# A change to a kernel

A Trainium2 kernel in Tile for eight cores. Each change is traced through the code before it is run; then its result is given, and at the end why.

## The inputs

From the reference program:

~~~python
D_MODEL = 1024
BATCH = 1
SEQ = 1024
DEPTH = 1
HEAD_DIM = 64
CONV_CH = 256
CONV_WIDTH = 31
N_Q_HEADS = 12
N_KV_HEADS = 4
Q_PER_KV = N_Q_HEADS // N_KV_HEADS
NSA_WIDTH = N_Q_HEADS * HEAD_DIM
MIX_WIDTH = CONV_CH + NSA_WIDTH
KV_WIDTH = N_KV_HEADS * HEAD_DIM
CMP_LEN = 32
CMP_STRIDE = 16
CMP_HIDDEN = 256
SEL_BLOCK = 64
SEL_TOPK = 8
WINDOW = 512
Q_BLOCK = 64
N_BRANCH = 3
FORCED_BONUS = 1000.0
D_FF = -(-8 * D_MODEL // (3 * 256)) * 256
IN_COLS = 2 * CONV_CH + NSA_WIDTH + 6 * KV_WIDTH + N_BRANCH * N_Q_HEADS
EPS = 1e-6
kernel_name = "hymba_conformer_nsa_alibi_trunk"
_drawn_inputs = setup_float32
def setup_float32(seed: int = 0) -> dict:
    key = jax.random.key(0)
    ks = jax.random.split(key, 20)
    f32 = jnp.float32
    def nrm(k, shape, scale):
        return jax.random.normal(k, shape, f32) * scale
    return {
        "x": nrm(ks[0], (BATCH, SEQ, D_MODEL), 1.0),
        "attn_norm": 1.0 + nrm(ks[1], (DEPTH, D_MODEL), 0.05),
        "w_in": nrm(ks[2], (DEPTH, D_MODEL, IN_COLS), D_MODEL ** -0.5),
        "conv_w": nrm(ks[3], (DEPTH, CONV_WIDTH, CONV_CH), CONV_WIDTH ** -0.5),
        "conv_b": nrm(ks[4], (DEPTH, CONV_CH), 0.01),
        "conv_ln_g": 1.0 + nrm(ks[5], (DEPTH, CONV_CH), 0.05),
        "conv_ln_b": nrm(ks[6], (DEPTH, CONV_CH), 0.01),
        "cmp_k_pe": nrm(ks[7], (DEPTH, CMP_LEN, HEAD_DIM), 0.1),
        "cmp_k_w1": nrm(ks[8], (DEPTH, CMP_LEN, HEAD_DIM, CMP_HIDDEN), (CMP_LEN * HEAD_DIM) ** -0.5),
        "cmp_k_w2": nrm(ks[9], (DEPTH, CMP_HIDDEN, HEAD_DIM), CMP_HIDDEN ** -0.5),
        "cmp_v_pe": nrm(ks[10], (DEPTH, CMP_LEN, HEAD_DIM), 0.1),
        "cmp_v_w1": nrm(ks[11], (DEPTH, CMP_LEN, HEAD_DIM, CMP_HIDDEN), (CMP_LEN * HEAD_DIM) ** -0.5),
        "cmp_v_w2": nrm(ks[12], (DEPTH, CMP_HIDDEN, HEAD_DIM), CMP_HIDDEN ** -0.5),
        "w_out": nrm(ks[13], (DEPTH, MIX_WIDTH, D_MODEL), MIX_WIDTH ** -0.5),
        "ffn_norm": 1.0 + nrm(ks[14], (DEPTH, D_MODEL), 0.05),
        "w_gate_up": nrm(ks[15], (DEPTH, D_MODEL, 2 * D_FF), D_MODEL ** -0.5),
        "w_down": nrm(ks[16], (DEPTH, D_FF, D_MODEL), D_FF ** -0.5),
        "final_norm": 1.0 + nrm(ks[17], (D_MODEL,), 0.05),
    }
def setup_float32(seed=0):
    import zlib
    import numpy as np
    out = dict(_drawn_inputs(seed))
    spreads = {}
    factors = {'conv_b': 8.0,
     'conv_ln_g': 2.922,
     'conv_ln_b': 21.595,
     'cmp_k_pe': 38.743,
     'cmp_v_pe': 2.899}
    for name, (base, spread) in spreads.items():
        noise = np.random.default_rng([zlib.crc32(name.encode()), seed]).standard_normal(out[name].shape)
        drawn = base * np.exp(spread * noise) if base else spread * noise
        out[name] = jnp.asarray(drawn.astype(out[name].dtype))
    for name, factor in factors.items():
        out[name] = (out[name] * factor).astype(out[name].dtype)
    return out
def setup_inputs():
    return {k: jnp.asarray(v).astype(jnp.bfloat16) for k, v in setup_float32(0).items()}
~~~

## The kernel

This version passes the check below. Lines that stand in the diff are not repeated here, as marked.

~~~python
import math
import numpy as np
import ml_dtypes
from concourse import mybir
import concourse.bass as bass
A = mybir.AluOpType
AF = mybir.ActivationFunctionType
AX = mybir.AxisListType
BF = mybir.dt.bfloat16
F32 = mybir.dt.float32
P = 128
D = 1024
DFF = 2816
NEG = -1e30
G8 = [list(range(8))]
NHC = 22
NCH = 11
def input_shard_spec():
    return {
        "cmp_k_w1": (None, None, None, "hbm"),
        "cmp_v_w1": (None, None, None, "hbm"),
        "cmp_k_w2": (None, "hbm", None),
        "cmp_v_w2": (None, "hbm", None),
    }
def _slopes():
    def p2(m):
        s = 2.0 ** (-8.0 / m)
        return [s ** (i + 1) for i in range(m)]
    return np.asarray(p2(8) + p2(16)[0::2][:4], dtype=np.float32)
def _bf(a):
    return np.ascontiguousarray(np.asarray(a, dtype=np.float32).astype(ml_dtypes.bfloat16))
def _tables():
    sl = _slopes().reshape(4, 3)
    hi = sl.astype(ml_dtypes.bfloat16).astype(np.float32)
    lo = sl - hi
    tq = np.zeros((4, 16, 4, 3, 128), np.float32)
# ... lines 37 to 43 stand in the diff
            kt = a - 1 + h
            if kt >= 0:
                for b in range(2):
                    tk[h, 2 * kt + b, a, :, b * 64:(b + 1) * 64] = 1.0
            else:
                tk[h, 20, a] = NEG
            tk[h, 16, a] = 128.0 * kt
            tk[h, 17, a] = 128.0 * kt
# ... lines 52 to 58 stand in the diff
    q = np.arange(128)[:, None]
    k = np.arange(128)[None, :]
    caus = np.where(k <= q, 0.0, NEG)
    edge = np.where(k > q, 0.0, NEG)
    t128 = np.zeros((128, 128 + 256 + 768), np.float32)
    t128[:, :128] = np.eye(128)
    t128[:, 128:256] = caus
    t128[:, 256:384] = edge
    t128[:, 384:768] = np.tile(caus.T, (1, 3))
    t128[:, 768:] = np.tile(edge.T, (1, 3))
    th = np.zeros((2, 128, 4 * 64 + 2 * 16), np.float32)
    n = np.arange(64)[None, :]
    jb = np.arange(16)[None, :]
    for h in range(2):
        for i in range(4):
            t = 128 * (h + 2 * i) + np.arange(128)[:, None]
            th[h, :, i * 64:(i + 1) * 64] = np.where((16 * n + 31 <= t) & (n < 63), 0.0, NEG)
            if i >= 2:
                cur = t // 64
                f = np.where((jb == 0) | (jb == cur) | (jb == cur - 1), 1000.0, 0.0)
                f = np.where(jb <= cur, f, NEG)
# ... lines 80 to 86 stand in the diff
    out = outs[0]
    T = {k: nc.inline_tensor(v, name="tbl_" + k) for k, v in _tables().items()}
    V, S, PE, SY, GP = nc.vector, nc.scalar, nc.tensor, nc.sync, nc.gpsimd
    sy_pid = SY.partition_id()
    sy_half = sy_pid % 2
    sy_g = (sy_pid >> 1).with_bounds(min_val=0, max_val=3)
    v_pid = V.partition_id()
    v_half = v_pid % 2
    v_g2 = (v_pid >> 1).with_bounds(min_val=0, max_val=3) * 2
    x2d = ins["x"][0]
    win = ins["w_in"][0]
    from contextlib import ExitStack
    es = ExitStack()
    with es:
        cst = es.enter_context(tc.sbuf_pool(name="cst", bufs=1))
        ps = es.enter_context(tc.psum_pool(name="ps", bufs=1))
        def s1(shape, dt=F32):
            return ps.tile(shape, dt, name="s1", tag="s1", bufs=2, padded_shape=None)
        def s2(shape, dt=F32):
            return ps.tile(shape, dt, name="s2", tag="s2", bufs=2)
        def trp(shape, dt=BF):
            return ps.tile(shape, dt, name="trp", tag="trp", bufs=1)
# ... lines 109 to 118 stand in the diff
        th = cst.tile([P, 288], BF, name="th")
        ident = t128[:, 0:128]
        mQ = t128[:, 128:384].rearrange("p (m k) -> p m k", m=2)
        mT = t128[:, 384:1152].rearrange("p (m k) -> p m k", m=2)
        xo = cst.tile([P, D], BF, name="xo")
        colsrc = cst.tile([114, 128], BF, name="colsrc")
        cols = cst.tile([P, 114], F32, name="cols")
        mixT = cst.tile([P, 8, 128], BF, name="mixT")
        gfin = cst.tile([P, D], BF, name="gfin")
        p1 = tc.sbuf_pool(name="p1", bufs=1)
        p1p = p1.__enter__()
        xh = p1p.tile([32, D], BF, name="xh")
        wA = p1p.tile([P, 8, 512], BF, name="wA")
        w1 = p1p.tile([P, 2, 16, 128], BF, name="w1")
        wB = p1p.tile([P, 8, 512], BF, name="wB")
        wQ = p1p.tile([P, 8, 768], BF, name="wQ")
        wV = p1p.tile([P, 8, 548], BF, name="wV")
        wC = p1p.tile([P, 8, 512], BF, name="wC")
        w2 = p1p.tile([P, 2, 64], BF, name="w2")
        hm = p1p.tile([32, 1], F32, name="hm")
        cb = p1p.tile([1, 256], BF, name="cb")
# ... lines 140 to 157 stand in the diff
        for i, nm in enumerate(("cmp_k_w2", "cmp_v_w2")):
            SY.dma_start(out=w2[:, i], in_=ins[nm][0])
        wload(wB[:, :, 0:256], 1792, 2048)
        wload(wB[:, :, 256:512], 2304, 2560)
        for kk in range(4):
            SY.dma_start(out=wQ[:, kk * 2:kk * 2 + 2],
                         in_=win[kk * 256:(kk + 1) * 256, 512:1280].rearrange("(k p) f -> p k f", p=P))
        wload(wV[:, :, 0:256], 2048, 2304)
        wload(wV[:, :, 256:548], 2560, 2852)
# ... lines 167 to 177 stand in the diff
        for kk in range(2):
            SY.dma_start(out=wC[:, kk * 4:kk * 4 + 4],
                         in_=win[kk * 512:(kk + 1) * 512, 0:512].rearrange("(k p) f -> p k f", p=P))
        later = []
        for kk in range(4):
            later.append(SY.dma_start(out=wout[:, 2 * kk:2 * kk + 2],
                                      in_=ins["w_out"][0][kk * 256:(kk + 1) * 256].rearrange("(k p) f -> p k f", p=P)))
        later.append(SY.dma_start(out=gfin[:], in_=ins["final_norm"][None, :].to_broadcast([P, D])))
        def wgu_load(t, c):
            for u in range(2):
                later.append(SY.dma_start(out=t[:, :, u],
                             in_=ins["w_gate_up"][0][:, u * DFF + c * 256:u * DFF + (c + 1) * 256]
                             .rearrange("(k p) f -> p k f", p=P)))
        for c in range(NA):
            wgu_load(wguA[c], c)
        def dep(after, before, why):
            tc.add_manual_dep(after.ins, before.ins.name,
# ... lines 195 to 208 stand in the diff
        h = p1p.tile([P, D], BF, name="h")
        hh = p1p.tile([32, D], BF, name="hh")
        hT = p1p.tile([P, 8, 160], BF, name="hT")
        S.activation(sq[:], xo[:], AF.Square, accum_out=ss[:, 0:1])
        rstd_of(rs[:, 0:1], ss[:, 0:1], P, 1.0 / D)
        V.tensor_scalar(h[:], xo[:], rs[:, 0:1], None, A.mult)
        tp = trp([P, 114])
        PE.transpose(tp[:], colsrc[:], ident[0:114, 0:114])
        V.tensor_copy(cols[:], tp[:])
        tp = trp([P, 8, 128])
        for k in range(8):
            PE.transpose(tp[:, k], h[:, k * 128:(k + 1) * 128], ident)
        V.tensor_tensor(hT[:, :, 32:160], tp[:], cols[:, 0:8].unsqueeze(2).to_broadcast([P, 8, 128]), A.mult)
        def hTo(k):
            return hT[:, k, 32:160]
        sC = p1p.tile([P, 8, 2, 64], BF, name="sC")
        sK = p1p.tile([64, 8, 2, 128], BF, name="sK")
        sQ = p1p.tile([64, 8, 3, 128], BF, name="sQ")
        sV = p1p.tile([P, 8, 137], BF, name="sV")
        rC = p1p.tile([P, 2, 8, 64], BF, name="rC")
        rK = p1p.tile([64, 9, 2, 128], BF, name="rK")
        rQ = p1p.tile([64, 8, 3, 128], BF, name="rQ")
        rV = p1p.tile([P, 9, 137], BF, name="rV")
        GP.memset(rK[:, 0:1], 0.0)
        GP.memset(rV[:, 0:1], 0.0)
        def a2a(dst, src, pat, stream, **kw):
            with tc.collective(replica_groups=G8, shared_outs=[dst], sems=1, stream=stream) as cc:
                (recv,) = cc.sems
                inc = cc.remote_dma_broadcast_einops(dst, src, remote_sem=recv, **{kw.get("kind", "rearrange"): pat})
                cc.wait_inc(recv, inc, acquire=[dst])
        pc = s1([P, 4, 128])
        for t in range(4):
            for k in range(8):
                PE.matmul(pc[:, t], wA[:, k, t * 128:(t + 1) * 128], hTo(k), start=(k == 0), stop=(k == 7))
        sCv = sC[:].rearrange("p (t g h) k u -> p t g h k u", t=2, g=2)
        pcv = pc[:].rearrange("p (k t) (u two) -> p k t u two", k=2, two=2)
        n = 0
        for kind in range(2):
            for gh in range(2):
                for par in range(2):
                    src = pcv[gh * 64:(gh + 1) * 64, kind, :, :, par].unsqueeze(2).to_broadcast([64, 2, 2, 64])
                    dst = sCv[par * 64:(par + 1) * 64, :, gh, :, kind, :]
                    if n % 2 == 0:
                        V.tensor_copy(dst, src)
                    else:
                        S.copy(dst, src)
                    n += 1
        a2a(rC[:], sC[:], "R p S k u -> S p k R u", "c")
        pk = s1([P, 4, 128])
        for t in range(4):
            for k in range(8):
                PE.matmul(pk[:, t], wB[:, k, t * 128:(t + 1) * 128], hTo(k), start=(k == 0), stop=(k == 7))
        sKv = sK[:].rearrange("p (t g h) b u -> p t g h b u", t=2, g=2)
        pkv = pk[:].rearrange("p (b t) u -> p b t u", b=2)
        n = 0
        for b in range(2):
            for gh in range(2):
                src = pkv[gh * 64:(gh + 1) * 64, b].unsqueeze(2).to_broadcast([64, 2, 2, 128])
                dst = sKv[:, :, gh, :, b, :]
                if n % 2 == 0:
                    V.tensor_copy(dst, src)
                else:
                    S.copy(dst, src)
                n += 1
        a2a(rK[:, 1:9], sK[:], "R p S b u -> S p R b u", "k")
        pq = s2([P, 6, 128])
        for t in range(6):
            for k in range(8):
                PE.matmul(pq[:, t], wQ[:, k, t * 128:(t + 1) * 128], hTo(k), start=(k == 0), stop=(k == 7))
        sQv = sQ[:].rearrange("p (g h) r u -> p g h r u", h=2)
        for hd in range(12):
            src = pq[(hd % 2) * 64:(hd % 2) * 64 + 64, hd // 2].unsqueeze(1).to_broadcast([64, 2, 128])
            dst = sQv[:, hd // 3, :, hd % 3, :]
            if hd % 2 == 0:
                V.tensor_scalar(dst, src, 0.125, None, A.mult)
# ... lines 284 to 289 stand in the diff
            PE.matmul(pv_[:], hTo(k), wV[:, k, 0:512], start=(k == 0), stop=(k == 7))
        for k in range(8):
            PE.matmul(pg[:], hTo(k), wV[:, k, 512:548], start=(k == 0), stop=(k == 7))
        sVv = sV[:].rearrange("p (g h) f -> p g h f", h=2)
        for b in range(2):
            src = pv_[:, b * 256:(b + 1) * 256].rearrange("p (g f) -> p g f", g=4).unsqueeze(2).to_broadcast([P, 4, 2, 64])
            (V.tensor_copy if b == 0 else S.copy)(sVv[:, :, :, b * 64:(b + 1) * 64], src)
# ... lines 297 to 354 stand in the diff
        GP.memset(ss[:, 1:2], 1.0)
        S.activation(sq[0:32], xh[:], AF.Square, accum_out=ss[0:32, 1:2])
        rstd_of(rs[0:32, 1:2], ss[0:32, 1:2], 32, 1.0 / D)
        V.tensor_scalar(hh[:], xh[:], rs[0:32, 1:2], hm[:, 0:1], A.mult, A.mult)
        tp = trp([P, 8, 32])
        for k in range(8):
            PE.transpose(tp[:, k], hh[:, k * 128:(k + 1) * 128], ident[0:32, 0:32])
        V.tensor_tensor(hT[:, :, 0:32], tp[:], cols[:, 0:8].unsqueeze(2).to_broadcast([P, 8, 32]), A.mult)
        yT = p1p.tile([P, 2, 160], BF, name="yT")
        ev = p1p.tile([P, 2, 160], F32, name="ev")
        pu = s1([P, 2, 160])
        pw = s1([P, 2, 160])
        for t in range(4):
# ... lines 368 to 377 stand in the diff
            for k in range(31):
                PE.matmul(o_, yT[:, ct, 2 + k:130 + k], diag[:, ct, k], start=(k == 0), stop=False)
            PE.matmul(o_, onesr[:], cb[:, ct * 128:(ct + 1) * 128], start=False, stop=True)
        bst = p1p.tile([P, 6], F32, name="bst")
        mv = p1p.tile([P, 2], F32, name="mv")
        crs = p1p.tile([P, 1], F32, name="crs")
        V.bn_stats(bst[:], pcv_[:])
        V.bn_aggr(mv[:], bst[:])
        rstd_of(crs[:], mv[:, 1:2], P, 1.0)
        yn = p1p.tile([P, 256], BF, name="yn")
        V.tensor_scalar(yn[:], pcv_[:], mv[:, 0:1], crs[:, 0:1], A.subtract, A.mult)
# ... lines 389 to 402 stand in the diff
                        rKC[:, bass.ds(v_g2 + 1, 1), 64:128].rearrange("p a f -> p (a f)"), A.add)
        p1.__exit__(None, None, None)
        for x in later:
            dep(x, last_al, "bulk loads after the first exchanges")
        p2p = es.enter_context(tc.sbuf_pool(name="p2", bufs=1, reuse_waits="tile"))
        wdn = p2p.tile([P, NHC, 1024], BF, name="wdn")
        wguB = [p2p.tile([P, 8, 2, 256], BF, name=f"wgu{c}") for c in range(NA, NCH)]
        wgu = wguA + wguB
        atc = tc.sbuf_pool(name="at", bufs=1)
        at = atc.__enter__()
        NB = 7
        for c in range(NA, NB):
            wgu_load(wgu[c], c)
        later.clear()
        for c in range(NB, NCH):
            wgu_load(wgu[c], c)
        for c in range(11):
            later.append(SY.dma_start(out=wdn[:, 2 * c:2 * c + 2],
                         in_=ins["w_down"][0][c * 256:(c + 1) * 256, :].rearrange("(k p) f -> p k f", p=P)))
        acc = at.tile([P, 4, 192], F32, name="acc")
        sO = at.tile([P, 8, 192], BF, name="sO")
        pT = {}
        def tiles_of(br, i):
            return list(range(0 if br == 0 else max(0, 2 * i - 3), 2 * i + 2))
        def pass1(br, i):
            tl = tiles_of(br, i)
            nchk = (len(tl) + 3) // 4
            mx = at.tile([P, 3, 2], F32, name="mx", tag="mx", bufs=3)
            for r in range(3):
                for c in range(nchk):
                    sub = tl[c * 4:c * 4 + 4]
                    pt = s1([P, 512])
# ... lines 435 to 446 stand in the diff
                m1 = m1[:]
            else:
                m1 = mx[:, :, 0]
# ... lines 450 to 473 stand in the diff
            tl = tiles_of(br, i)
            pt_ = pT[(br, i)]
            po = ps.tile([P, 3, 65], F32, name="po", tag="po", bufs=1)
            for r in range(3):
# ... lines 478 to 483 stand in the diff
            dst = acc[:, i].rearrange("p (r f) -> p r f", r=3)
            if br == 1:
                V.tensor_tensor(dst, po[:, :, 0:64], cf[:].unsqueeze(2).to_broadcast([P, 3, 64]), A.mult)
            else:
                tmp = at.tile([P, 192], F32, name="tmpo", tag="tmpo", bufs=2)
                V.tensor_tensor(tmp[:].rearrange("p (r f) -> p r f", r=3), po[:, :, 0:64],
                                cf[:].unsqueeze(2).to_broadcast([P, 3, 64]), A.mult)
                sOv = sO[:].rearrange("p (i h) f -> p i h f", h=2)
                GP.tensor_tensor(sOv[:, i, 0], tmp[:], acc[:, i], A.add)
                GP.tensor_copy(sOv[:, i, 1], sOv[:, i, 0])
        def cmp_scores():
            sc = s2([P, 2, 512])
# ... lines 496 to 502 stand in the diff
            scv = sc[:, :, 0:384].rearrange("p a (b n) -> p a b n", n=64)
            cm = at.tile([P, 12], F32, name="cm")
            cmv = cm[:].rearrange("p (a b) -> p a b", a=2)
            V.tensor_reduce(cmv, scv, AX.X, A.max)
            V.tensor_scalar(cm[:], cm[:], -1e20, None, A.max)
            pcs = at.tile([P, 12, 64], F32, name="pcs")
            pcsv = pcs[:].rearrange("p (a b) n -> p a b n", a=2)
            V.tensor_tensor(pcsv, scv, cmv.unsqueeze(3).to_broadcast([P, 2, 6, 64]), A.subtract)
            S.activation(pcs[:], pcs[:], AF.Exp)
            cs = at.tile([P, 12], F32, name="cs")
            V.tensor_reduce(cs[:], pcs[:], AX.X, A.add)
            V.tensor_scalar(cs[:], cs[:], 1e-30, None, A.max)
            V.reciprocal(cs[:], cs[:])
            V.tensor_tensor(pcs[:], pcs[:], cs[:].unsqueeze(2).to_broadcast([P, 12, 64]), A.mult)
            pcb = at.tile([P, 12, 64], BF, name="pcb")
            GP.tensor_copy(pcb[:], pcs[:])
            pv4 = pcs[:].rearrange("p (i r) n -> p i r n", r=3)
            ph = at.tile([P, 2, 64], F32, name="ph")
            V.tensor_tensor(ph[:], pv4[:, 2:4, 0], pv4[:, 2:4, 1], A.add)
            V.tensor_tensor(ph[:], ph[:], pv4[:, 2:4, 2], A.add)
            imp = at.tile([P, 2, 16], F32, name="imp")
            V.tensor_reduce(imp[:], ph[:].rearrange("p i (j e) -> p i j e", e=4), AX.X, A.add)
            V.tensor_tensor(imp[:, :, 1:16], imp[:, :, 1:16], ph[:, :, 3:60:4], A.add)
            V.tensor_tensor(imp[:], imp[:], th[:, 256:288].rearrange("p (i j) -> p i j", i=2), A.add)
            t8 = at.tile([P, 2, 8], F32, name="t8")
            rep = at.tile([P, 2, 16], F32, name="rep")
            sb = at.tile([P, 2, 16], BF, name="sb")
            for i in range(2):
                V.max(t8[:, i], imp[:, i])
                V.match_replace(rep[:, i], t8[:, i], imp[:, i], -3e30)
            V.tensor_tensor(rep[:], rep[:], imp[:], A.is_equal)
            V.tensor_scalar(sb[:], rep[:], NEG, None, A.mult)
            tp = trp([16, 2, 128])
            for i in range(2):
                PE.transpose(tp[:, i], sb[:, i], ident)
            for i in range(2):
                V.tensor_copy(qa[0][64:80, 2 + i], tp[:, i].unsqueeze(1).to_broadcast([16, 3, 128]))
            return pcb
        def cmp_pv(pcb):
            pcT = at.tile([64, 12, 128], BF, name="pcT")
            for hf in range(2):
                tp = trp([64, 6, 128])
                for z in range(6):
                    PE.transpose(tp[:, z], pcb[:, hf * 6 + z], ident)
                V.tensor_copy(pcT[:, hf * 6:hf * 6 + 6], tp[:])
            for i in range(4):
                po = ps.tile([P, 3, 64], F32, name="po", tag="po", bufs=1)
                for r in range(3):
                    PE.matmul(po[:, r], pcT[:, i * 3 + r], vc[:], start=True, stop=True)
                tmp = at.tile([P, 192], F32, name="tmpo", tag="tmpo", bufs=2)
# ... lines 553 to 569 stand in the diff
        at = es.enter_context(tc.sbuf_pool(name="ff", bufs=1, reuse_waits="tile"))
        oc = at.tile([P, 4, 192], BF, name="oc")
        ocp = V.tensor_copy(oc[:], rO[:].rearrange("p (g h) f -> p g h f", h=2)[:, :, bass.ds(v_half, 1), :]
                      .rearrange("p g h f -> p (g h) f"))
        for x in later:
            dep(x, ocp, "rest of the weights after the exchange")
        ocf = oc[:].rearrange("p g f -> p (g f)")
        tp = trp([P, 6, 128])
        for t in range(6):
            PE.transpose(tp[:, t], ocf[:, t * 128:(t + 1) * 128], ident)
        V.tensor_copy(mixT[:, 2:8], tp[:])
        px = s2([P, 2, 512])
        for f in range(2):
            for k in range(8):
                PE.matmul(px[:, f], mixT[:, k], wout[:, k, f * 512:(f + 1) * 512], start=(k == 0), stop=(k == 7))
        x2 = at.tile([P, D], F32, name="x2")
        V.tensor_tensor(x2[:], px[:].rearrange("p a b -> p (a b)"), xo[:], A.add)
        sq2 = at.tile([P, D], BF, name="sq2")
        fs = at.tile([P, 2], F32, name="fs")
        frs = at.tile([P, 2], F32, name="frs")
        S.activation(sq2[:], x2[:], AF.Square, accum_out=fs[:, 0:1])
        rstd_of(frs[:, 0:1], fs[:, 0:1], P, 1.0 / D)
        h2 = at.tile([P, D], BF, name="h2")
        V.tensor_scalar(h2[:], x2[:], frs[:, 0:1], None, A.mult)
        h2T = at.tile([P, 8, 128], BF, name="h2T")
        tp = trp([P, 8, 128])
        for k in range(8):
            PE.transpose(tp[:, k], h2[:, k * 128:(k + 1) * 128], ident)
        V.tensor_tensor(h2T[:], tp[:], cols[:, 8:16].unsqueeze(2).to_broadcast([P, 8, 128]), A.mult)
        act = at.tile([P, NHC, 128], BF, name="act")
        for c in range(NCH):
            pgu = s1([P, 2, 2, 128])
            for u in range(2):
                for z in range(2):
                    for k in range(8):
                        PE.matmul(pgu[:, u, z], wgu[c][:, k, u, z * 128:(z + 1) * 128], h2T[:, k],
                                  start=(k == 0), stop=(k == 7))
            sg = at.tile([P, 2, 128], F32, name="sg", tag="sg", bufs=2)
            S.activation(sg[:], pgu[:, 0], AF.Silu)
            V.tensor_tensor(act[:, 2 * c:2 * c + 2], pgu[:, 1], sg[:], A.mult)
        pd = s2([P, 2, 512])
        for k in range(NHC):
            for f in range(2):
                PE.matmul(pd[:, f], act[:, k], wdn[:, k, f * 512:(f + 1) * 512], start=(k == 0), stop=(k == NHC - 1))
        x3 = at.tile([P, D], F32, name="x3")
        V.tensor_tensor(x3[:], pd[:].rearrange("p a b -> p (a b)"), x2[:], A.add)
        S.activation(sq2[:], x3[:], AF.Square, accum_out=fs[:, 1:2])
        rstd_of(frs[:, 1:2], fs[:, 1:2], P, 1.0 / D)
        yo = at.tile([P, D], BF, name="yo")
        V.scalar_tensor_tensor(yo[:], x3[:], frs[:, 1:2], gfin[:], A.mult, A.mult)
        rY = cst.tile([P, 8, D], BF, name="rY", tag="wout")
        a2a(rY[:], yo[:], "R p f -> S p R f", "y", kind="repeat")
        SY.dma_start(out=out[0].rearrange("(r p) f -> p r f", p=P), in_=rY[:])
~~~

## The check

Each version is built for the chip and then run in the instruction-level simulator with its race detector on. The run must end, and the outputs must be finite and agree with the reference within bounds. A version can fail by a data race, a semaphore race, a deadlock, NaN or inf, wrong values, a read of memory that it has not written, or a refusal by the build. The simulator fills memory that was never written with NaN and refuses most reads of bytes that still belong to an earlier tile. Tile gives a tile its slot at its first write; tiles of one tag take their slots in the order in which the code first writes them, while other ready work may be reordered; a deadlock over slots is found when the kernel is built.

## Change 1, to the kernel above

~~~diff
--- before.py
+++ after.py
@@ -37,7 +37,7 @@
     for r, v in enumerate((hi, lo, hi, lo)):
         tq[:, r] = v[:, None, :, None]
     tq[:, 4] = 1.0
-    tk = np.zeros((2, 34, 8, 2, 128), np.float32)
+    tk = np.zeros((2, 64, 8, 2, 128), np.float32)
     j = np.arange(128)
     for h in range(2):
         for a in range(8):
@@ -52,7 +52,7 @@
             tk[h, 18, a] = j
             tk[h, 19, a] = j
     tk[:, 32:34] = 1.0
-    tkc = np.zeros((32, 64), np.float32)
+    tkc = np.zeros((64, 64), np.float32)
     tkc[16] = 16.0 * np.arange(64)
     tkc[17] = tkc[16]
     tkc[20, 63] = NEG
@@ -80,7 +80,7 @@
                 th[h, :, 256 + (i - 2) * 16:256 + (i - 1) * 16] = f
     hm = np.ones((8, 32, 1), np.float32)
     hm[0] = 0.0
-    return dict(tq=_bf(tq.reshape(4, 16, 1536)), tk=_bf(tk.reshape(2, 34, 2048)), tkc=_bf(tkc),
+    return dict(tq=_bf(tq.reshape(4, 16, 1536)), tk=_bf(tk.reshape(2, 64, 2048)), tkc=_bf(tkc),
                 t128=_bf(t128), th=_bf(th), hm=hm)
 def kernel(tc, ins, outs):
     nc = tc.nc
@@ -109,10 +109,10 @@
         wout = cst.tile([P, 8, 1024], BF, name="wout", tag="wout")
         NA = 4
         wguA = [cst.tile([P, 8, 2, 256], BF, name=f"wgu{c}") for c in range(NA)]
-        kaug = cst.tile([98, 8, 2, 128], BF, name="kaug")
+        kaug = cst.tile([P, 8, 2, 128], BF, name="kaug")
         vaug = cst.tile([P, 8, 2, 65], BF, name="vaug")
-        qa = [cst.tile([98, 4, 3, 128], BF, name=f"qa{b}") for b in range(2)]
-        kcaug = cst.tile([96, 64], BF, name="kcaug")
+        qa = [cst.tile([P, 4, 3, 128], BF, name=f"qa{b}") for b in range(2)]
+        kcaug = cst.tile([P, 64], BF, name="kcaug")
         vc = cst.tile([64, 64], BF, name="vc")
         gates = cst.tile([P, 4, 9], F32, name="gates")
         t128 = cst.tile([P, 1152], BF, name="t128")
@@ -140,18 +140,19 @@
         onesr = p1p.tile([1, 128], BF, name="onesr")
         def wload(dst, c0, c1, engine=SY):
             engine.dma_start(out=dst, in_=win[:, c0:c1].rearrange("(k p) f -> p k f", p=P))
-        SY.dma_start(out=xo[:], in_=x2d[bass.ds(sy_pid * 128, 128), :])
+        a_pid = S.partition_id()
+        S.dma_start(out=xo[:], in_=x2d[bass.ds(a_pid * 128, 128), :])
         S.dma_start(out=t128[:, 0:128], in_=T["t128"][:, 0:128])
-        S.dma_start(out=colsrc[52:114], in_=ins["conv_w"][0].rearrange("k (c f) -> (k c) f", f=128))
         S.dma_start(out=colsrc[0:8], in_=ins["attn_norm"][0].rearrange("(a b) -> a b", b=128))
-        S.dma_start(out=colsrc[8:16], in_=ins["ffn_norm"][0].rearrange("(a b) -> a b", b=128))
-        S.dma_start(out=colsrc[16:18], in_=ins["conv_ln_g"][0].rearrange("(a b) -> a b", b=128))
-        S.dma_start(out=colsrc[18:20], in_=ins["conv_ln_b"][0].rearrange("(a b) -> a b", b=128))
-        S.dma_start(out=colsrc[20:36], in_=ins["cmp_k_pe"][0].rearrange("(a l) d -> a (l d)", l=2))
-        S.dma_start(out=colsrc[36:52], in_=ins["cmp_v_pe"][0].rearrange("(a l) d -> a (l d)", l=2))
-        for kk in range(2):
-            SY.dma_start(out=wA[:, kk * 4:kk * 4 + 4],
-                         in_=win[kk * 512:(kk + 1) * 512, 1280:1792].rearrange("(k p) f -> p k f", p=P))
+        GP.dma_start(out=colsrc[52:114], in_=ins["conv_w"][0].rearrange("k (c f) -> (k c) f", f=128))
+        GP.dma_start(out=colsrc[8:16], in_=ins["ffn_norm"][0].rearrange("(a b) -> a b", b=128))
+        GP.dma_start(out=colsrc[16:18], in_=ins["conv_ln_g"][0].rearrange("(a b) -> a b", b=128))
+        GP.dma_start(out=colsrc[18:20], in_=ins["conv_ln_b"][0].rearrange("(a b) -> a b", b=128))
+        GP.dma_start(out=colsrc[20:36], in_=ins["cmp_k_pe"][0].rearrange("(a l) d -> a (l d)", l=2))
+        GP.dma_start(out=colsrc[36:52], in_=ins["cmp_v_pe"][0].rearrange("(a l) d -> a (l d)", l=2))
+        for kk in range(4):
+            SY.dma_start(out=wA[:, kk * 2:kk * 2 + 2],
+                         in_=win[kk * 256:(kk + 1) * 256, 1280:1792].rearrange("(k p) f -> p k f", p=P))
         for i, nm in enumerate(("cmp_k_w1", "cmp_v_w1")):
             SY.dma_start(out=w1[:, i],
                          in_=ins[nm][0].rearrange("(j two) d h -> (two d) j h", two=2))
@@ -167,11 +168,11 @@
         for b in range(2):
             SY.dma_start(out=qa[b][80:96].rearrange("p a b c -> p (a b c)"),
                          in_=T["tq"][bass.ds(sy_g, 1)].rearrange("a p f -> (a p) f"))
-        SY.dma_start(out=kaug[64:98].rearrange("p a b c -> p (a b c)"),
+        SY.dma_start(out=kaug[64:128].rearrange("p a b c -> p (a b c)"),
                      in_=T["tk"][bass.ds(sy_half, 1)].rearrange("a p f -> (a p) f"))
         SY.dma_start(out=t128[:, 128:], in_=T["t128"][:, 128:])
         SY.dma_start(out=th[:], in_=T["th"][bass.ds(sy_half, 1)].rearrange("a p f -> (a p) f"))
-        SY.dma_start(out=kcaug[64:96], in_=T["tkc"][:, :])
+        SY.dma_start(out=kcaug[64:128], in_=T["tkc"][:, :])
         SY.dma_start(out=xh[:], in_=x2d[bass.ds((sy_pid * 128 + 992) % 1024, 32), :])
         SY.dma_start(out=hm[:], in_=T["hm"][bass.ds(sy_pid, 1)].rearrange("a p o -> (a p) o"))
         SY.dma_start(out=cb[:], in_=ins["conv_b"][:, :])
@@ -195,14 +196,21 @@
                               mybir.DependencyInfo(mybir.DependencyClass.Sync, mybir.DependencyReason.DATA), reason=why)
         GP.memset(onesr[:], 1.0)
         GP.memset(vaug[:, :, :, 64:65], 1.0)
-        GP.memset(qa[0][64:80], 0.0)
-        GP.memset(qa[1][64:80], 0.0)
+        GP.memset(qa[0][64:128], 0.0)
+        GP.memset(qa[1][64:128], 0.0)
         GP.memset(vc[:], 0.0)
         GP.memset(kcaug[0:64], 0.0)
+        I32 = mybir.dt.int32
         def rstd_of(dst, ss, n, scale):
-            V.tensor_scalar(dst, ss, scale, 1e-6, A.mult, A.add)
-            S.activation(dst, dst, AF.Ln)
-            S.activation(dst, dst, AF.Exp, scale=-0.5)
+            w = cst.tile([P, 4], F32, name="nw", tag="nw", bufs=2)
+            a_, t_ = w[0:n, 0:1], w[0:n, 1:2]
+            V.tensor_scalar(a_, ss, scale, 1e-6, A.mult, A.add)
+            V.tensor_scalar(t_.bitcast(I32), a_.bitcast(I32), 1, None, A.logical_shift_right)
+            V.tensor_scalar(dst.bitcast(I32), t_.bitcast(I32), -1, 0x5F3759DF, A.mult, A.add)
+            for _ in range(3):
+                V.scalar_tensor_tensor(t_, dst, dst, a_, A.mult, A.mult)
+                V.tensor_scalar(t_, t_, -0.5, 1.5, A.mult, A.add)
+                V.tensor_tensor(dst, dst, t_, A.mult)
         sq = p1p.tile([P, D], BF, name="sq")
         ss = p1p.tile([P, 2], F32, name="ss")
         rs = p1p.tile([P, 2], F32, name="rs")
@@ -284,6 +292,41 @@
             else:
                 S.activation(dst, src, AF.Copy, scale=0.125)
         a2a(rQ[:], sQ[:], "R p S r u -> S p R r u", "q")
+        colsb = p1p.tile([P, 32], BF, name="colsb")
+        V.tensor_copy(colsb[:], cols[:, 20:52])
+        ppe = s1([P, 2])
+        for kind in range(2):
+            for j in range(16):
+                PE.matmul(ppe[:, kind:kind + 1], w1[:, kind, j], colsb[:, kind * 16 + j:kind * 16 + j + 1],
+                          start=(j == 0), stop=(j == 15))
+        pcol = p1p.tile([P, 2], F32, name="pcol")
+        npcol = p1p.tile([P, 2], F32, name="npcol")
+        V.tensor_copy(pcol[:], ppe[:])
+        V.tensor_scalar(npcol[:], ppe[:], 0.5, None, A.mult)
+        pH = s1([P, 2, 64])
+        for kind in range(2):
+            rv = rC[:, kind].rearrange("p r u -> p (r u)").rearrange("p (n e) -> p e n", e=8)
+            flat = rC[:, kind].rearrange("p r u -> p (r u)")
+            for j in range(16):
+                rhs = flat[:, j:j + 62 * 8 + 1:8]
+                PE.matmul(pH[:, kind, 0:63], w1[:, kind, j], rhs, start=(j == 0), stop=(j == 15))
+        eh = p1p.tile([P, 2, 64], F32, name="eh")
+        hs = p1p.tile([P, 2, 64], BF, name="hs")
+        for kind in range(2):
+            S.activation(eh[:, kind, 0:63], pH[:, kind, 0:63], AF.Tanh, scale=0.5, bias=npcol[:, kind:kind + 1])
+        hp = p1p.tile([P, 2, 64], F32, name="hp")
+        for kind in range(2):
+            V.tensor_scalar(hp[:, kind, 0:63], pH[:, kind, 0:63], pcol[:, kind:kind + 1], 0.5, A.add, A.mult)
+        V.scalar_tensor_tensor(hs[:, :, 0:63], eh[:, :, 0:63], 1.0, hp[:, :, 0:63], A.add, A.mult)
+        sKC = p1p.tile([64, 128], F32, name="sKC")
+        rKC = p1p.tile([64, 8, 128], F32, name="rKC")
+        GP.memset(sKC[:], 0.0)
+        pkc = s1([64, 2, 64])
+        PE.matmul(pkc[:, 0, 0:63], w2[:, 0], hs[:, 0, 0:63], start=True, stop=True)
+        PE.matmul(pkc[0:63, 1, :], hs[:, 1, 0:63], w2[:, 1], start=True, stop=True)
+        V.tensor_copy(sKC[:, 0:63], pkc[:, 0, 0:63])
+        V.tensor_copy(sKC[0:63, 64:128], pkc[0:63, 1, :])
+        a2a(rKC[:], sKC[:], "R p f -> S p R f", "kc", kind="repeat")
         pv_ = s1([P, 512])
         pg = s1([P, 36])
         for k in range(8):
@@ -297,58 +340,10 @@
         V.tensor_copy(sVv[:, :, :, 128:137],
                       pg[:].rearrange("p (g f) -> p g f", g=4).unsqueeze(2).to_broadcast([P, 4, 2, 9]))
         a2a(rV[:, 1:9], sV[:], "R p S f -> S p R f", "v")
-        colsb = p1p.tile([P, 32], BF, name="colsb")
-        V.tensor_copy(colsb[:], cols[:, 20:52])
-        ppe = s1([P, 2])
-        for kind in range(2):
-            for j in range(16):
-                PE.matmul(ppe[:, kind:kind + 1], w1[:, kind, j], colsb[:, kind * 16 + j:kind * 16 + j + 1],
-                          start=(j == 0), stop=(j == 15))
-        pcol = p1p.tile([P, 2], F32, name="pcol")
-        npcol = p1p.tile([P, 2], F32, name="npcol")
-        V.tensor_copy(pcol[:], ppe[:])
-        V.tensor_scalar(npcol[:], ppe[:], -1.0, None, A.mult)
-        pH = s1([P, 2, 64])
-        for kind in range(2):
-            rv = rC[:, kind].rearrange("p r u -> p (r u)").rearrange("p (n e) -> p e n", e=8)
-            flat = rC[:, kind].rearrange("p r u -> p (r u)")
-            for j in range(16):
-                rhs = flat[:, j:j + 62 * 8 + 1:8]
-                PE.matmul(pH[:, kind, 0:63], w1[:, kind, j], rhs, start=(j == 0), stop=(j == 15))
-        eh = p1p.tile([P, 2, 64], F32, name="eh")
-        hs = p1p.tile([P, 2, 64], BF, name="hs")
-        for kind in range(2):
-            S.activation(eh[:, kind, 0:63], pH[:, kind, 0:63], AF.Exp, scale=-1.0, bias=npcol[:, kind:kind + 1])
-        V.tensor_scalar(eh[:, :, 0:63], eh[:, :, 0:63], 1.0, None, A.add)
-        V.reciprocal(eh[:, :, 0:63], eh[:, :, 0:63])
-        for kind in range(2):
-            V.scalar_tensor_tensor(hs[:, kind, 0:63], pH[:, kind, 0:63], pcol[:, kind:kind + 1], eh[:, kind, 0:63],
-                                   A.add, A.mult)
-        sKC = p1p.tile([64, 128], F32, name="sKC")
-        rKC = p1p.tile([64, 8, 128], F32, name="rKC")
-        GP.memset(sKC[:], 0.0)
-        pkc = s1([64, 2, 64])
-        PE.matmul(pkc[:, 0, 0:63], w2[:, 0], hs[:, 0, 0:63], start=True, stop=True)
-        PE.matmul(pkc[0:63, 1, :], hs[:, 1, 0:63], w2[:, 1], start=True, stop=True)
-        V.tensor_copy(sKC[:, 0:63], pkc[:, 0, 0:63])
-        V.tensor_copy(sKC[0:63, 64:128], pkc[0:63, 1, :])
-        a2a(rKC[:], sKC[:], "R p f -> S p R f", "kc", kind="repeat")
-        for b in range(2):
-            V.tensor_copy(qa[b][0:64].rearrange("p i r u -> p i (r u)"),
-                          rQ[:].rearrange("p (i h) r u -> p i h (r u)", h=2)[:, :, bass.ds(v_half, 1), :]
-                          .rearrange("p i h f -> p (i h) f"))
-        V.tensor_copy(kaug[0:64].rearrange("p a b c -> p a (b c)"),
-                      rK[:].rearrange("p a b c -> p a (b c)")[:, bass.ds(v_half, 8), :])
-        for b in range(2):
-            last_al = V.tensor_copy(vaug[:, :, b, 0:64], rV[:, bass.ds(v_half, 8), b * 64:(b + 1) * 64])
-        V.tensor_copy(gates[:], rV[:, 1:9, 128:137].rearrange("p (i h) f -> p i h f", h=2)[:, :, bass.ds(v_half, 1), :]
-                      .rearrange("p i h f -> p (i h) f"))
-        S.activation(gates[:], gates[:], AF.Exp, scale=-1.0)
-        V.tensor_scalar(gates[:], gates[:], 1.0, None, A.add)
-        V.reciprocal(gates[:], gates[:])
-        gv = gates[:].rearrange("p i (r b) -> p i r b", b=3)
         diag = p1p.tile([P, 2, 31, 128], BF, name="diag")
-        cwv = cols[:, 52:114].rearrange("p (k c) -> p c k", c=2)
+        cwh = p1p.tile([P, 62], F32, name="cwh")
+        V.tensor_scalar(cwh[:], cols[:, 52:114], 0.5, None, A.mult)
+        cwv = cwh[:].rearrange("p (k c) -> p c k", c=2)
         for ct in range(2):
             for k in range(31):
                 V.tensor_scalar(diag[:, ct, k], ident, cwv[:, ct, k:k + 1], None, A.mult)
@@ -368,10 +363,8 @@
             dst = pu if t < 2 else pw
             for k in range(8):
                 PE.matmul(dst[:, t % 2], wC[:, k, t * 128:(t + 1) * 128], hT[:, k, :], start=(k == 0), stop=(k == 7))
-        S.activation(ev[:], pw[:], AF.Exp, scale=-1.0)
-        V.tensor_scalar(ev[:], ev[:], 1.0, None, A.add)
-        V.reciprocal(ev[:], ev[:])
-        V.tensor_tensor(yT[:], pu[:], ev[:], A.mult)
+        S.activation(ev[:], pw[:], AF.Tanh, scale=0.5)
+        V.scalar_tensor_tensor(yT[:], ev[:], 1.0, pu[:], A.add, A.mult)
         pcv_ = s1([P, 256])
         for ct in range(2):
             o_ = pcv_[:, ct * 128:(ct + 1) * 128]
@@ -389,14 +382,27 @@
         tp = trp([P, 2, 128])
         for ct in range(2):
             PE.transpose(tp[:, ct], yn[:, ct * 128:(ct + 1) * 128], ident)
+        lnh = p1p.tile([P, 4], F32, name="lnh")
+        V.tensor_scalar(lnh[:], cols[:, 16:20], 0.5, None, A.mult)
         yl = p1p.tile([P, 2, 128], F32, name="yl")
         ye = p1p.tile([P, 2, 128], F32, name="ye")
         for ct in range(2):
-            V.tensor_scalar(yl[:, ct], tp[:, ct], cols[:, 16 + ct:17 + ct], cols[:, 18 + ct:19 + ct], A.mult, A.add)
-        S.activation(ye[:], yl[:], AF.Exp, scale=-1.0)
-        V.tensor_scalar(ye[:], ye[:], 1.0, None, A.add)
-        V.reciprocal(ye[:], ye[:])
-        V.tensor_tensor(mixT[:, 0:2], yl[:], ye[:], A.mult)
+            V.tensor_scalar(yl[:, ct], tp[:, ct], lnh[:, ct:ct + 1], lnh[:, 2 + ct:3 + ct], A.mult, A.add)
+        S.activation(ye[:], yl[:], AF.Tanh)
+        V.scalar_tensor_tensor(mixT[:, 0:2], ye[:], 1.0, yl[:], A.add, A.mult)
+        for b in range(2):
+            V.tensor_copy(qa[b][0:64].rearrange("p i r u -> p i (r u)"),
+                          rQ[:].rearrange("p (i h) r u -> p i h (r u)", h=2)[:, :, bass.ds(v_half, 1), :]
+                          .rearrange("p i h f -> p (i h) f"))
+        V.tensor_copy(kaug[0:64].rearrange("p a b c -> p a (b c)"),
+                      rK[:].rearrange("p a b c -> p a (b c)")[:, bass.ds(v_half, 8), :])
+        for b in range(2):
+            last_al = V.tensor_copy(vaug[:, :, b, 0:64], rV[:, bass.ds(v_half, 8), b * 64:(b + 1) * 64])
+        V.tensor_copy(gates[:], rV[:, 1:9, 128:137].rearrange("p (i h) f -> p i h f", h=2)[:, :, bass.ds(v_half, 1), :]
+                      .rearrange("p i h f -> p (i h) f"))
+        S.activation(gates[:], gates[:], AF.Tanh, scale=0.5)
+        V.tensor_scalar(gates[:], gates[:], 0.5, 0.5, A.mult, A.add)
+        gv = gates[:].rearrange("p i (r b) -> p i r b", b=3)
         V.tensor_tensor(kcaug[0:64, 0:63], rKC[:, bass.ds(v_g2, 1), 0:63].rearrange("p a f -> p (a f)"),
                         rKC[:, bass.ds(v_g2 + 1, 1), 0:63].rearrange("p a f -> p (a f)"), A.add)
         V.tensor_tensor(vc[:], rKC[:, bass.ds(v_g2, 1), 64:128].rearrange("p a f -> p (a f)"),
@@ -435,12 +441,13 @@
                     w = len(sub) * 128
                     masks = [(2 * i + 1, 0)] + ([(2 * i - 3, 1)] if br == 1 and 2 * i - 3 >= 0 else [])
                     masks = [(a, m) for a, m in masks if a in sub]
-                    PE.matmul(pt[:, 0:w], qa[br][0:96, i, r], kaug[0:96, sub[0]:sub[-1] + 1, br],
+                    PE.matmul(pt[:, 0:w], qa[br][:, i, r], kaug[:, sub[0]:sub[-1] + 1, br],
                               start=True, stop=(not masks))
                     for mi, (a, m) in enumerate(masks):
                         o0 = (a - sub[0]) * 128
                         PE.matmul(pt[:, o0:o0 + 128], ident, mQ[:, m], start=False, stop=(mi == len(masks) - 1))
                     V.tensor_reduce(mx[:, r, c:c + 1], pt[:, 0:w], AX.X, A.max)
+                    yield
             if nchk == 2:
                 m1 = at.tile([P, 3], F32, name="m1", tag="m1", bufs=2)
                 V.tensor_tensor(m1[:], mx[:, :, 0], mx[:, :, 1], A.max)
@@ -450,24 +457,26 @@
             nm = at.tile([P, 3, 2], BF, name="nm", tag="nm", bufs=2)
             V.tensor_scalar(nm[:, :, 0], m1, -1.0, None, A.mult)
             V.scalar_tensor_tensor(nm[:, :, 1], m1, -1.0, nm[:, :, 0], A.mult, A.subtract)
+            yield
             tp = trp([2, 3, 128])
             for r in range(3):
                 PE.transpose(tp[:, r], nm[:, r], ident)
             S.copy(qa[br][96:98, i], tp[:])
         def pass2(br, i):
             tl = tiles_of(br, i)
-            pt_ = at.tile([P, 8, 384], BF, name="pT", tag="pT", bufs=2)
+            pt_ = at.tile([P, 8, 384], BF, name="pT", tag="pT", bufs=3)
             pT[(br, i)] = pt_
             for c in range(0, len(tl), 2):
                 sub = tl[c:c + 2]
                 p2_ = s2([P, 2, 512])
                 for z, a in enumerate(sub):
                     m = 0 if a == 2 * i + 1 else (1 if br == 1 and a == 2 * i - 3 else None)
-                    PE.matmul(p2_[:, z, 0:384], kaug[0:98, a, br], qa[br][0:98, i].rearrange("p r u -> p (r u)"),
+                    PE.matmul(p2_[:, z, 0:384], kaug[:, a, br], qa[br][:, i].rearrange("p r u -> p (r u)"),
                               start=True, stop=(m is None))
                     if m is not None:
                         PE.matmul(p2_[:, z, 0:384], ident, mT[:, m], start=False, stop=True)
                 S.activation(pt_[:, c:c + len(sub)], p2_[:, 0:len(sub), 0:384], AF.Exp)
+                yield
         def gate_bc(i, b):
             return gv[:, i, :, b]
         def pv(br, i):
@@ -478,6 +487,7 @@
                 for z, a in enumerate(tl):
                     PE.matmul(po[:, r], pt_[:, z, r * 128:(r + 1) * 128], vaug[:, a, br],
                               start=(z == 0), stop=(z == len(tl) - 1))
+                yield
             cf = at.tile([P, 3], F32, name="cf", tag="cf", bufs=2)
             V.reciprocal(cf[:], po[:, :, 64])
             V.tensor_tensor(cf[:], cf[:], gate_bc(i, 1 if br == 0 else 2), A.mult)
@@ -496,7 +506,7 @@
             for i in range(4):
                 o0 = (i % 2) * 192
                 for r in range(3):
-                    PE.matmul(sc[:, i // 2, o0 + r * 64:o0 + (r + 1) * 64], qa[1][0:96, i, r], kcaug[:],
+                    PE.matmul(sc[:, i // 2, o0 + r * 64:o0 + (r + 1) * 64], qa[1][:, i, r], kcaug[:],
                               start=True, stop=False)
                     PE.matmul(sc[:, i // 2, o0 + r * 64:o0 + (r + 1) * 64], ident, th[:, i * 64:(i + 1) * 64],
                               start=False, stop=True)
@@ -553,17 +563,25 @@
                 V.tensor_tensor(tmp[:].rearrange("p (r f) -> p r f", r=3), po[:],
                                 gate_bc(i, 0).unsqueeze(2).to_broadcast([P, 3, 64]), A.mult)
                 GP.tensor_tensor(acc[:, i], acc[:, i], tmp[:], A.add)
-        units = [(1, 0), (1, 1), (1, 2), (1, 3), (0, 0), (0, 1), (0, 2), (0, 3)]
-        pass1(*units[0])
-        for ui, u in enumerate(units):
+        units = [(1, 1), (1, 2), (1, 3), (1, 0), (0, 0), (0, 1), (0, 2), (0, 3)]
+        def weave(*gens):
+            gens = [g for g in gens if g is not None]
+            while gens:
+                for g in list(gens):
+                    try:
+                        next(g)
+                    except StopIteration:
+                        gens.remove(g)
+        U = len(units)
+        weave(pass1(*units[0]))
+        for ui in range(U + 1):
             if ui == 1:
                 pcb = cmp_scores()
             if ui == 4:
                 cmp_pv(pcb)
-            if ui + 1 < len(units):
-                pass1(*units[ui + 1])
-            pass2(*u)
-            pv(*u)
+            weave(pass1(*units[ui + 1]) if ui + 1 < U else None,
+                  pass2(*units[ui]) if ui < U else None,
+                  pv(*units[ui - 1]) if ui >= 1 else None)
         rO = cst.tile([P, 8, 192], BF, name="rO")
         a2a(rO[:], sO[:], "R p S f -> S p R f", "o")
         atc.__exit__(None, None, None)
~~~

### Trace

1. The diff, hunk by hunk:
 - `tk` grows to 64 rows and `tkc` to 64 rows, and the return reshapes to match.
 - `kaug`, `qa`, `kcaug` become 128 partitions.
 - `xo` loads from the scalar queue with `a_pid`. Most `colsrc` loads move to GpSimd, and `wA` loads in four pieces.
 - The `kaug` and `kcaug` DMAs cover 64:128. The `qa` DMA stays at 80:96.
 - `GP.memset(qa[b][64:80])` becomes `qa[b][64:128]`.
 - `rstd_of` becomes a bit-trick seed plus three Newton steps, with tag `nw`, 2 bufs.
 - The compression block moves ahead of `pv_`, and its silu uses Tanh.
 - The `qa`/`kaug`/`vaug`/`gates` copies move after the convolution, and the conv gates use Tanh.
 - `pass1`, `pass2`, `pv` become generators. Matmuls contract over 128 rows, and `pT` gets 3 slots.
 - Units are reordered and run through `weave`.

2. Tables. `kaug[64:128]` takes 64 rows of 2048, matching `tk.reshape(2, 64, 2048)`. Row 64+r holds `tk[:, r]`. Rows 80 to 83 hold key positions, row 84 holds NEG for `kt < 0`, rows 96:98 are 1, and rows 98:128 are zero. `kcaug[64:128]` gets 64 rows: positions at 80 and 81, NEG at 84 in column 63, zero elsewhere. Every row of both tiles has a writer, since 0:64 comes from the copies and the memset.

3. Who writes `qa` rows 64:128? In program order the first write is `SY.dma_start(out=qa[b][80:96]...)` from `T["tq"]`, for b = 0 and 1. It carries slope hi, lo, hi, lo in rows 80 to 83 and `tq[:, 4] = 1.0` in row 84. Later in the code come `GP.memset(qa[0][64:128], 0.0)` and `GP.memset(qa[1][64:128], 0.0)`. Before the change the memset ended at row 80 and was disjoint from the DMA. It now covers rows 80:96.

4. Can the memset land before the DMA? Tile records the write-after-write dependence in the order of the code, so the memset waits for the DMA and is the final writer. Does anything write rows 80:96 again? The later writers of `qa` are `qa[b][0:64]` (the rQ copy), `qa[0][64:80, 2 + i]` in `cmp_scores`, and `qa[br][96:98, i]` in `pass1`. None touches 80:96. All omitted ranges of the listing are filled by the diff, and none holds another load of `tq`. Rows 80:96 of both tiles are therefore zero at every matmul.

5. The consequence, with numbers. In `pass1` and `pass2` rows 80 to 83 should add slope × (128·kt + j). They now add 0, so the ALiBi term is gone for every head on both branches. For slope 0.5 a key 20 positions back should lose 10 in the exponent and now loses nothing. Row 84 also gives 0 × NEG = 0, so for half 0, tile a = 0 (kt = -1) has score 0 in place of -1e30. Its value rows are zero from the `rV[:, 0:1]` memset, but the `vaug` ones column adds exp(0 − max) to the denominator for 128 absent keys. `cmp_scores` loses its position term too, which alters the importance ranking and the selected blocks.

6. Does this give NaN instead? The products are 0 × -1e30 = 0, which is finite. The causal and edge masks still come through `mQ`, `mT`, `th`. Every softmax sum holds the diagonal key. The result is finite and wrong.

7. Would reading `qa` rows 96:98 before the maxima exist be an unwritten read? The memset covers 96:128, so the first `pass1` sees 0 against ones. In `cmp_scores` the stored negative maxima meet zero `kcaug` rows. The memset closes this one.

8. `rstd_of`: the shift runs on raw bits and is exact. The -1 multiply and the add run in fp32, so the seed is rounded by around a hundred units in its integer form, a relative change near 1e-5. Three steps of y(1.5 − 0.5·a·y²) remove it. `w[0:n]` and `dst` are written before they are read.

9. Tanh forms. sigmoid(x) = 0.5(1 + tanh(x/2)). `hp` = 0.5(pH + pcol) and `npcol` = 0.5·pcol match. In the conv, `yT` is twice the gated value and `cwh` halves the taps; the bias `cb` is added unscaled, as it must be. `lnh` halves both gain and bias, and Tanh acts on the halved value. All agree.

10. Weave and slots. PSUM banks: s1 2, s2 2×2, trp 1, po 1, total 8. On trip ui, `pass1` is on unit ui+1, `pass2` on ui, `pv` on ui−1. Each s1, s2 and trp tile is finished between two yields. `po` is open across yields of `pv`, but no other `po` is written until that weave ends. At ui = 4 `cmp_pv` runs before the weave, after `pv` of unit 2, so `acc[:, 0..3]` needs units 0 to 3: unit 3 (`(1, 0)`) is handled by `pv` only in the weave of ui = 4, after `cmp_pv`.

11. That is a second fault. `cmp_pv` at ui = 4 does `GP.tensor_tensor(acc[:, i], acc[:, i], tmp[:], A.add)` for i = 0, while `acc[:, 0]` is first written by `pv(1, 0)`, an A.mult write, which comes afterwards. At ui = 1, 2, 3 `pv` ran on units 0, 1, 2, that is i = 1, 2, 3. So `acc[:, 0]` is read before any write: NaN fill, or a refused read. The write by `pv(1, 0)` then replaces the sum, so no NaN from it would reach the output, but the read itself happens on every schedule.

12. Space. The constant pool is about 74784 bytes (32-byte rounding), `p2` 102400, `at` about 35104 with three `pT` slots of 6144. The sum is 212288, under about 208 KiB. It fits by about 500.

13. Weighing. The zeroed ALiBi rows are certain but show only when outputs are compared. The read of `acc[:, 0]` before its first write is also certain, and the simulator meets it during the run, before any comparison. The NaN fill could be what is reported, yet the cause is memory that was never written. The forecast is a failure as an unwritten read, with wrong values behind it.

Verdict before the run: it reads memory that it has not written, or goes out of bounds (chance of passing: 2 in 100).

### Result

The version read memory that it had not written, or went out of bounds.

~~~text
concourse.bass_interp.WorkerFailure: Worker process crashed during simulation: 1 (exit code 1), 2 (exit code 1), 3 (exit code 1), 4 (exit code 1), 5 (exit code 1), 6 (exit code 1), 7 (exit code 1), 8 (exit code 1)
Worker 1 raised RuntimeError: Attempt to read data for sbuf tensor acc_786 (id: 80) accessed memory that's potentially conflicting with
- diag_511 (line 343, id: 59)
(The other workers' errors are in this exception's `raised`, and on stderr.)
~~~

## Trying a fix

Step 11 found it: `acc_786` is `acc`, and the bytes at `acc[:, 0]` still belong to `diag_511` when `cmp_pv` at `ui == 4` reads them. Unit `(1, 0)` must come first. Step 4's memsets, which erase rows 80:96 of both `qa` tiles, are mended too.

~~~diff
--- before.py
+++ after.py
@@ -197,6 +197,7 @@
         GP.memset(onesr[:], 1.0)
         GP.memset(vaug[:, :, :, 64:65], 1.0)
-        GP.memset(qa[0][64:128], 0.0)
-        GP.memset(qa[1][64:128], 0.0)
+        for b in range(2):
+            GP.memset(qa[b][64:80], 0.0)
+            GP.memset(qa[b][96:128], 0.0)
         GP.memset(vc[:], 0.0)
         GP.memset(kcaug[0:64], 0.0)
@@ -578,5 +579,5 @@
             if ui == 1:
                 pcb = cmp_scores()
-            if ui == 4:
+            if ui == 5:
                 cmp_pv(pcb)
             weave(pass1(*units[ui + 1]) if ui + 1 < U else None,
~~~

After the weave of `ui = 4` all four `acc` slices are written; the first branch 0 `pv`, which reads `acc`, is traced in the weave of `ui = 5`, behind `cmp_pv`. The split memsets and the DMA cover rows 64:128 of `qa` once, so the ALiBi rows survive. No tile is added; `pcb` and `vc` merely live one trip longer. What remains is a hidden race or a value error in the new arithmetic, which looks unlikely. Chance of passing: 85 in 100.

The patched version passed the check.

The pass bears out both mends together; neither hunk was tested alone, and the patched version was not run on a chip. The patch cures both faults. It keeps the weave, the `units` order and the 128-row tiles, and gives up only the earlier place of `cmp_pv` in program order. Calling `cmp_pv` after the weave of trip 4 would do as well, as would full memsets ahead of the `tq` loads.

## Why change 1 failed

Tile takes dependences from the order of the code, so an accumulate traced before the first write of its slice has no write of that slice to wait for. Before the change, `pv(*u)` ended each trip, so four trips filled `acc` before trip 4. Now `pv` lags by one trip: any order of `units` leaves the fourth slice late. Likewise, of two overlapping writes the one later in the code stands; the old memsets ended at row 80.

The values would be wrong on a chip too: by the code, `pv(1, 0)` would overwrite the sum and drop the compressed branch for i = 0.

The trace in hindsight. The forecast was right, and step 11 decided it. The message settles its open choice between NaN fill and a refused read: the read was refused.

Steps 3 to 5 name a second fault, the `memset` wiping the `tq` rows 80:96. The failing run stopped before any output was compared, so it did not report this fault. The patched version lacks it, since its memsets cover 64:80 and 96:128 and leave those rows to the DMAs.

One sentence of step 6 is too wide: "Every softmax sum holds the diagonal key" does not hold for `cmp_scores`. Its keys are compressed blocks, and for a query at t < 31 the `th` table masks them all. That sum is 0, and `V.tensor_scalar(cs[:], cs[:], 1e-30, None, A.max)` keeps its reciprocal finite, so the step's conclusion stands.

Step 12 gives its pool totals without their working. Recounted from the printed tiles at 32-byte rounding, they come out the same: 74784, 102400 and 35104, in all 212288 bytes.

To carry over. When a loop is software-pipelined or its work list reordered, list by trip which slice each stage writes first, and check that every accumulate placed at a fixed trip comes after the first write of each slice it reads.
